# A change to a kernel

A Trainium2 kernel in raw Bass. Each change is traced through the code before it is run; then its result is given, and at the end why.

## The inputs

From the reference program:

~~~python
D_MODEL = 1024
BATCH = 1
SEQ = 512
DEPTH = 1
D_MIX = D_MODEL
N_MIXERS = 4
GROUP_W = D_MIX // N_MIXERS
HEAD_DIM = 64
N_HEADS_G = GROUP_W // HEAD_DIM
SSD_STATE = 128
SSD_CONV = 4
SSD_CHUNK = 128
RWKV_DECAY_LORA = 32
RWKV_A_LORA = 32
RWKV_GATE_LORA = 64
RWKV_GN_EPS = 64e-5
GLA_DK = GROUP_W // 2
GLA_HEAD_K = GLA_DK // N_HEADS_G
GLA_GATE_LORA = 16
GLA_GATE_TAU = 16.0
GLA_CHUNK = 64
MLSTM_CONV = 4
MLSTM_CHUNK = 64
N_EXPERTS = 32
TOP_K = 4
D_EXPERT = D_MODEL
SWIGLU_LIMIT = 7.0
SWIGLU_ALPHA = 1.702
EXPERT_BLOCK = 128
PLE_DIM = 256
DEEPNORM_ALPHA = (2 * DEPTH) ** 0.25
DEEPNORM_BETA = (8 * DEPTH) ** -0.25
LN_EPS = 1e-5
NORM_EPS = 1e-5
SSD_SPLITS = (GROUP_W, GROUP_W, SSD_STATE, SSD_STATE, N_HEADS_G)
RWKV_SPLITS = (GROUP_W, GROUP_W, GROUP_W, RWKV_DECAY_LORA, RWKV_A_LORA, RWKV_GATE_LORA)
GLA_SPLITS = (GLA_DK, GLA_DK, GROUP_W, GLA_GATE_LORA, GROUP_W)
MLSTM_SPLITS = (GROUP_W, GROUP_W, GROUP_W, N_HEADS_G, N_HEADS_G, GROUP_W)
DEPTH_2 = 2
def setup_inputs(seed=0):
    out = dict(first_inputs(seed))
    for name, value in second_inputs(seed + 1).items():
        if name != "x":
            out[name + "_2"] = value
    return out
def setup_inputs(seed=0):
    import zlib
    import numpy as np
    out = dict(_drawn_inputs(seed))
    spreads = {}
    factors = {'mlstm_i_b': 8.0,
     'da_lambda_2': 3.295,
     'da_norm_g_2': 21.443,
     'hg_lb_fwd_2': 8.0,
     'hg_lb_bwd_2': 8.0,
     'hg_norm_g_2': 29.585,
     'conv_b_2': 6.618,
     'mem_2': 3.163,
     'w_mem_kv_2': 3.192}
    for name, (base, spread) in spreads.items():
        noise = np.random.default_rng([zlib.crc32(name.encode()), seed]).standard_normal(out[name].shape)
        drawn = base * np.exp(spread * noise) if base else spread * noise
        out[name] = __import__('jax').numpy.asarray(drawn.astype(out[name].dtype))
    for name, factor in factors.items():
        out[name] = (out[name] * factor).astype(out[name].dtype)
    return out
~~~

## The kernel

This version passes the check below. Parts that the changes do not touch are left out, as marked.

~~~python
from contextlib import ExitStack, contextmanager
import numpy as np
import concourse.bass as bass
from concourse import mybir
F32 = mybir.dt.float32
I32 = mybir.dt.int32
F32R = mybir.dt.float32r
ALU = mybir.AluOpType
ACT = mybir.ActivationFunctionType
AX = mybir.AxisListType
P = 128
S = 512
# ... lines 13 to 18 left out
FT = FF // P
MEM = 256
# ... lines 21 to 206 left out
def project(K, w, n_tiles, kt, high, low, n, out, residual=None, alpha=1.0, ring=4):
# ... lines 208 to 210 left out
    with ExitStack() as ctx:
# ... lines 212 to 214 left out
        acc = K.ps(ctx, "acc", [P, ring, 512])
# ... lines 216 to 305 left out
        self.K.nc.tensor.matmul(self.mu, weight, total, start=True, stop=True).then_inc(self.shift, 1)
# ... lines 307 to 330 left out
        mm = K.nc.tensor.matmul(out[32 * c:32 * c + 32, 0:P], weight, sq[:, c * P:(c + 1) * P], start=False, stop=stop)
    return mm
class Norm:
    def __init__(self, K, x, gain, bias, mu, spare, sq, root, sems, idle, high=None, low=None):
        self.idle = idle
        self.K, self.x, self.gain, self.bias, self.mu, self.spare, self.sq = K, x, gain, bias, mu, spare, sq
# ... lines 337 to 484 left out
        bank = K.ps(ctx, "bank", [P, 4, NT, P])
# ... lines 486 to 516 left out
        self.loaded, (self.w_high, self.w_low, self.product, self.taken), self.stored = sems[3:5], sems[5:9], sems[9:11]
# ... lines 518 to 569 left out
def recurrences(K, U, e, ends, g, bonus, y, memory):
    nc = K.nc
    L = [slice(c * P, (c + 1) * P) for c in range(NT)]
# ... lines 573 to 578 left out
    with ExitStack() as ctx:
# ... lines 580 to 612 left out
        with stage(nc, *names, *MEMORY_SEMS) as (block, *sems):
# ... lines 614 to 855 left out
            def _(act):
# ... lines 857 to 865 left out
                def m_exps(q):
# ... lines 867 to 915 left out
                for q in range(LAST):
# ... lines 917 to 919 left out
                    if q == 2:
                        act.wait_ge(l_var, 1)
                        act.wait_ge(r_scaled, 2)
                        nc.scalar.activation(root[:, :, :], B[:, 3, 0:2 * P].rearrange("p (a b) -> p a b", a=2), ACT.Sqrt,
                                             bias=K.c("eps", P, 0, 1)).then_inc(l_root, 1)
                act.wait_ge(m_summed, LAST)
                nc.scalar.activation(dn[:, :, :], B[:, 0:2, :], ACT.Abs).then_inc(m_abs, 1)
                for q in range(LAST):
# ... lines 928 to 935 left out
                    if q == 5:
                        act.wait_ge(m_var, 1)
                        act.wait_ge(l_scaled, 2)
                        nc.scalar.activation(root[:, :, :], B[:, 0, 0:2 * P].rearrange("p (a b) -> p a b", a=2), ACT.Sqrt,
                                             bias=K.c("eps", P, 0, 1)).then_inc(m_root, 1)
# ... lines 941 to 1135 left out
def opening(K, a, x, y, U, lora, gate_up, g, bonus, e):
    nc = K.nc
    L = [slice(c * P, (c + 1) * P) for c in range(NT)]
# ... lines 1139 to 1145 left out
    with ExitStack() as c1:
# ... lines 1147 to 1175 left out
        py, pz, pzt = ([G[:, 2 * f + i, :].rearrange("p (g t) -> p g t", t=64) for i in range(2)] for f in range(3))
# ... lines 1177 to 1199 left out
        with stage(nc, *names) as (block, *sems):
# ... lines 1201 to 1431 left out
            def _(act):
# ... lines 1433 to 1441 left out
                def after(n):
                    act.wait_ge(product, n + 1)
                    if n == U_TILES - 10:
                        act.wait_ge(bonus_ready, 1)
                        act.wait_ge(turned, 2)
                    if n == U_TILES - 2:
                        act.wait_ge(active, len(CONVS))
                    nc.scalar.activation(U[:, IN_ORDER[n], :], W[:, n % 2, :], ACT.Copy).then_inc(taken, 1)
                    if n + 2 < U_TILES:
                        high_part(n + 2)
# ... lines 1452 to 1496 left out
                nc.scalar.activation(ends[:, :, :, :], ends[:, :, :, :], ACT.Exp).then_inc(exps, 1)
                def gates_in():
                    act.wait_ge(logit, 1)
                    act.wait_ge(mixed, 7)
                    nc.scalar.activation(e[:, 0, :], G[:, 4, :], ACT.Identity, bias=K.col("gla_gate_b")).then_inc(logit_taken, 1)
# ... lines 1502 to 1514 left out
                def gates_log():
                    step.all()
                    nc.scalar.activation(ge, ge, ACT.Ln, bias=1.0).then_inc(gate_logs, 1)
                    nc.scalar.activation(e[:, 1, :], e[:, 1, :], ACT.Ln, bias=1.0).then_inc(gate_logs, 1)
# ... lines 1519 to 1776 left out
def arrival(K, a, x, y, gates, kept, saved, gain, bias):
    nc = K.nc
    with ExitStack() as ctx:
# ... lines 1780 to 1797 left out
        top = K.sb(ctx, "top", [P, NT, 8])
# ... lines 1799 to 1801 left out
        total = K.sb(ctx, "total", [P, NT, 1])
        one = K.sb(ctx, "onehot", [P, NT, TOP_K, EXPERTS])
        total_x = K.sb(ctx, "x_sum", [P, S])
        acc = K.ps(ctx, "acc", [P, 2, S])
        bank = K.ps(ctx, "bank", [P, 2, S])
# ... lines 1807 to 1813 left out
        with stage(nc, *names, *NORM_SEMS) as (block, *sems):
# ... lines 1815 to 1817 left out
            norm = Norm(K, x, gain, bias, mu[:, :], spare[:, :], lambda j: sq[:, j, :], root[:, :], sems[len(names):], bank[:, 0, :])
# ... lines 1819 to 1908 left out
            def _(act):
# ... lines 1910 to 1924 left out
                for k in range(DT):
                    act.wait_ge(turned, k + 1)
                    nc.scalar.activation(xt[:, :, k * P:(k + 1) * P], slots[k % 4].rearrange("p (j m) -> p j m", m=P), ACT.Copy).then_inc(tokens, 1)
                    if k == 2:
                        act.wait_ge(shifted, 1)
                        nc.scalar.activation(ex[:, :, :], ex[:, :, :], ACT.Exp).then_inc(exps, 1)
            @block.vector
            def _(dve):
# ... lines 1933 to 1947 left out
                for n in range(DT):
# ... lines 1949 to 1956 left out
                    nc.vector.scalar_tensor_tensor(x[:, n, :], x[:, n, :], ALPHA1, acc[:, n % 2, :], ALU.mult, ALU.add).then_inc(taken, 1)
# ... lines 1958 to 1968 left out
                nc.vector.tensor_tensor(ex[:, :, :], top[:, :, 0:TOP_K], top[:, :, 0:1].to_broadcast([P, NT, TOP_K]), ALU.subtract).then_inc(shifted, 1)
# ... lines 1970 to 1992 left out
def mixture(K, a, x, gates, kept, saved, gain, shift):
    nc = K.nc
    w, spill, x_rows, y_rows = a["exp_w"], a["expert_rows"], a["x_rows"], a["y_rows"]
    b_in, bias = a["exp_b_down"], a["bias_parts"]
    with ExitStack() as ctx:
# ... lines 1998 to 2004 left out
        top = K.sb(ctx, "top7", [P, 2])
# ... lines 2006 to 2008 left out
        before = K.sb(ctx, "before", [P, NT - 1, EXPERTS])
# ... lines 2010 to 2038 left out
        with stage(nc, *[f"loaded{r}" for r in range(RAW)], "mask_ready", "placed", "few_ready", "number_ready", "g_high", "copied", "gates_turned",
# ... lines 2040 to 2087 left out
            def _(pool):
                def bias_of(e):
                    for g in range(4):
                        pool.dma_start(brow[32 * g:32 * g + 2, :].bitcast(F32),
                                       bias[bass.ds(e, 1), :, g * 512:(g + 1) * 512].rearrange("a b n -> (a b) n")).then_inc(bias_in, 16)
# ... lines 2093 to 2225 left out
            def _(act):
# ... lines 2227 to 2231 left out
                def weighted(e, odd, d):
# ... lines 2233 to 2236 left out
                    nc.scalar.activation(y[:, odd, d * 512:(d + 1) * 512], pd[:, d, :], ACT.Copy, scale=gneg[:, odd:odd + 1]).then_inc(y_ready, 1)
                def gate(e, c):
                    act.wait_ge(used, e * CHUNKS + (4 * c + 2))
                    nc.scalar.activation(rl[:, :], pu[:, 2 * c, :], ACT.Relu, scale=-1.0, bias=top[:, 0:1]).then_inc(relu, 1)
                    act.wait_ge(relu, e * 2 + (c + 1))
                    nc.scalar.activation(sg[:, :], rl[:, :], ACT.Sigmoid, scale=-SWIGLU_ALPHA, bias=top[:, 1:2]).then_inc(sigmoid, 1)
# ... lines 2243 to 2286 left out
            def _(dve):
# ... lines 2288 to 2320 left out
                def pay(e, odd):
                    dve.wait_ge(returned, e + 1)
                    nc.vector.tensor_reduce(gneg[:, odd:odd + 1], pslot[:, 0:2], AX.X, ALU.add, negate=True).then_inc(paid, 1)
# ... lines 2324 to 2375 left out
                nc.vector.memset(top[:, 0:1], SWIGLU_LIMIT).then_inc(ones_ready, 1)
                nc.vector.memset(top[:, 1:2], SWIGLU_LIMIT * SWIGLU_ALPHA).then_inc(ones_ready, 1)
# ... lines 2378 to 2400 left out
class RestOfExperts:
    def __init__(self, K, ctx, sems, over, over_ready, x_in, w, bias, late, out, pu, pd):
        self.nc, self.over, self.over_ready, self.x_in, self.w, self.bias, self.late, self.out, self.pd = K.nc, over, over_ready, x_in, w, bias, late, out, pd
# ... lines 2404 to 2420 left out
    def sync(self, sp, used):
        with self.some(sp):
            sp.wait_ge(used, EXPERTS * CHUNKS)
            sp.dma_start(self.x[:, :, :], self.x_in).then_inc(self.x_loaded, 16)
            with sp.Fori(0, EXPERTS) as e:
                sp.wait_ge(self.added, e * DT + 2)
                sp.dma_start(self.gate[:, :], self.late[bass.ds(e, 1), :].to_broadcast([P, S])).then_inc(self.loaded, 16)
                sp.dma_start(self.brow[:, :], self.bias[bass.ds(e, 1), :]).then_inc(self.loaded, 16)
# ... lines 2429 to 2464 left out
    def scalar(self, act):
        with self.some(act):
            with act.Fori(0, EXPERTS) as e:
                for j in range(FJ):
                    act.wait_ge(self.clipped, e * FJ + (j + 1))
                    self.nc.scalar.activation(self.sg[:, j % 2, :], self.gt[:, j % 2, :], ACT.Sigmoid, scale=SWIGLU_ALPHA).then_inc(self.sigmoid, 1)
# ... lines 2471 to 2501 left out
class Embedding:
    def __init__(self, K, ctx, sems, a, x, gain, bias, acc, bank, mu, spare):
        self.K, self.nc, self.a, self.x, self.acc, self.bank = K, K.nc, a, x, acc, bank
# ... lines 2505 to 2524 left out
        self.norm = Norm(K, x, gain, bias, mu, spare, lambda j: yt[:, j // 2, (j % 2) * S:(j % 2) * S + S], root[:, :], sems[n:], bank[2])
# ... lines 2526 to 2537 left out
    def tensor(self, pe):
        K, nc, x, norm, acc, bank = self.K, self.nc, self.x, self.norm, self.acc, self.bank
# ... lines 2540 to 2600 left out
    def scalar(self, act):
        nc, acc, norm = self.nc, self.acc, self.norm
# ... lines 2603 to 2607 left out
        for t in range(DT):
            act.wait_ge(self.e_made, t + 1)
            nc.scalar.activation(self.e[:, t, :], acc[t % 2], ACT.Copy).then_inc(self.e_taken, 1)
# ... lines 2611 to 2615 left out
        for n in range(DT):
# ... lines 2617 to 2619 left out
            nc.scalar.activation(self.g[:, n % 2, :], acc[n % 2], ACT.Sigmoid).then_inc(self.gate, 1)
# ... lines 2621 to 2695 left out
NTILE = 36
T_FF, T_Q, T_I, T_FB, T_DQ, T_DK, T_DV, T_MX, T_G = 0, 4, 8, 12, 16, 20, 24, 28, 31
OUT_UNITS = [(t, f) for f in (0, 1) for t in range(4)] + [(t, f) for t in range(4, 8) for f in (0, 1)]
def mixers(K, a, layer, x, cs, sn, gain, bias):
# ... lines 2700 to 2702 left out
    with ExitStack() as ctx:
# ... lines 2704 to 2709 left out
        with ExitStack() as c1:
# ... lines 2711 to 2733 left out
            top = K.sb(c1, "top", [P, 2, 2])
            total = K.sb(c1, "total", [P, 2, 2])
            mtop = K.sb(c1, "mtop", [P, 2, 2])
            mtotal = K.sb(c1, "mtotal", [P, 2, 2])
            acc = K.ps(c1, "acc", [P, 2, 512])
# ... lines 2739 to 2744 stand in the diff
            dq, dk, dv = quad["dq"], quad["dk"], quad["dv"]
            dvt, hgate, mx, dout = quad["hff"], quad["hfb"], quad["hq"], quad["sums"]
            prob, mem_kv, mout = quad["z0"], quad["vt"], quad["z1"]
# ... lines 2748 to 2758 left out
            pT = attt[:, 0:1024].rearrange("p (a t q) -> p a t q", a=2, q=P)
            mvt = attt[:, 1024:2048].rearrange("p (t c) -> p t c", t=2)
            kv_k = mem_kv[:, 0:2, :].rearrange("p a (h m) -> p (a h) m", m=MEM)
            kv_v = mem_kv[:, 2:4, :].rearrange("p a (h m) -> p (a h) m", m=MEM)
            att4 = att[:, :, :].rearrange("p c (h t) -> p c h t", t=P)
            kt4 = z[0][:, :, :].rearrange("p c (h m) -> p c h m", m=P)
            vt3, dvt3 = vt, dvt
            probs = prob[:, :, :].rearrange("p (a c) s -> p a c s", a=2)
            mprobs = mem_p[:, :].rearrange("p (a m) -> p a m", m=MEM)
            mT = turned_t[:, :].rearrange("p (a t q) -> p a t q", a=2, q=P)
            flat = lambda t: t[:, :, :].rearrange("p h s -> p (h s)")
            destination = ([kk[0][:, t, :] for t in range(4)] + [q[:, t, :] for t in range(4)] + [hout[:, t, :] for t in range(4)]
                           + [kk[1][:, t, :] for t in range(4)] + [dq[:, t, :] for t in range(4)] + [dk[:, t, :] for t in range(4)]
                           + [dv[:, t, :] for t in range(4)] + [mx[:, t, :] for t in range(3)] + [hgate[:, t, :] for t in range(4)] + [mx[:, 3, :]])
# ... lines 2773 to 2776 left out
            def unit_width(n):
                return D if n < NTILE else 6 * P
            def raw_of(n):
                return ahead[n][0] if n < given else raw[:, n % 3, 0:unit_width(n)]
            def high_of(n):
                return ahead[n][1] if n < given else wh[:, n % 3, 0:unit_width(n)]
            def bank_of(n):
                return L[:, 3, :] if n == 2 else acc[:, n % 2 if n < 30 else 0, :]
            def order(d):
                return list(range(NT - 1, -1, -1)) if d else list(range(NT))
            def half_of(i):
                return 4 << (i - 1)
            def query_side(ap, i, d):
# ... lines 2790 to 2795 left out
            names = ["loaded0", "loaded1", "loaded2", "mem_in", "high_ready", "low_ready", "product", "taken", "lam_prod", "lam_sum",
                     "lam_exp", "own", "lb_diff", "lb_ready", "gate_in", "clamped", "logs", "k_ready", "q_ready", "offset", "decay",
# ... lines 2798 to 2804 stand in the diff
            with stage(nc, *names) as (block, *sems):
                (loaded0, loaded1, loaded2, mem_in, high_ready, low_ready, product, taken, lam_prod, lam_sum,
                 lam_exp, own, lb_diff, lb_ready, gate_in, clamped, logs, k_ready, q_ready, offset, decay,
# ... lines 2808 to 2814 stand in the diff
                early = Early(K, x, 6, K.mu[:, :], K.spare[:, :], lambda j: kk[j // 4][:, j % 4, :], sems[-len(NORM_SEMS) - len(EARLY_SEMS):-len(NORM_SEMS)])
                norm = Norm(K, x, gain, bias, X0[:, :], X1[:, :], lambda j: xsq[j // 4][:, j % 4, :], turned_t[:, 0:P],
                            norm_sems, acc[:, 0, :], high, low)
# ... lines 2818 to 2820 left out
                tile_in = {0: (32, 0), 1: (32, 1), 2: (33, 0), 3: (33, 1), 4: (34, 0), 5: (34, 1), 6: (35, 0), 8: (35, 1)}
                @block.sync
                def _(sp):
# ... lines 2824 to 2827 left out
                    for n in range(2 * given, NTILE + len(OUT_UNITS)):
                        if n >= 3:
                            sp.wait_ge(low_ready, n - 2)
                        if n >= NTILE:
                            t, f = OUT_UNITS[n - NTILE]
# ... lines 2833 to 2838 left out
                        if n == T_MX + 3:
                            sp.wait_ge(chunk_done, 8)
                            sp.dma_start(mem_kv[:, :, :].rearrange("p h (a m) -> p (h a) m", m=MEM), a["mem_kv"][layer]).then_inc(mem_in, 16)
                    for u in range(FIRST_TILES):
                        n = NTILE + len(OUT_UNITS) + u
# ... lines 2844 to 2853 left out
                def _(pe):
# ... lines 2855 to 2893 left out
                    def lam():
                        pe.wait_ge(lam_prod, 1)
                        nc.tensor.matmul(X1[:, 0:2], K.c("ones", 64), pr[:, :], start=True, stop=True).then_inc(lam_sum, 1)
# ... lines 2897 to 2980 left out
                    def rot(i):
                        pe.wait_ge(taken, T_DQ + i + 1)
                        pe.wait_ge(rot_used, i) if i else pe.wait_ge(lam_exp, 1)
                        src = dq if i < 4 else dk
                        nc.tensor.matmul(X1[:, :], K.c("rot"), src[:, i % 4, :], start=True, stop=True).then_inc(rot_done, 1)
                    def turn_dv(t):
# ... lines 2987 to 2993 left out
                        for c in range(NT):
                            mm = nc.tensor.transpose((X1, X0)[t % 2][:, c * P:(c + 1) * P], dv[:, t, c * P:(c + 1) * P], K.c("ident"))
# ... lines 2996 to 3015 left out
                    def scores(n):
                        h, j = steps[n]
                        if n == 0:
                            pe.wait_ge(roped, 8)
                        if n < 2:
                            pe.wait_ge(h_normed, 2 * n + 2)
                        if n >= 2:
                            pe.wait_ge(a_exps, 2 * (n - 1))
                        for c in (0, 1):
                            r = slice(64 * c, 64 * c + 64)
                            mm = nc.tensor.matmul(L[:, 2 * (n % 2) + c, :], dq[r, h, j * P:(j + 1) * P], dk[r, h, :], start=True, stop=True)
                        mm.then_inc(a_scored, 1)
                    def turn(n):
                        pe.wait_ge(a_mixed, n + 1)
# ... lines 3030 to 3046 stand in the diff
                            pe.wait_ge(m_stored, t)
                        else:
                            pe.wait_ge(mem_in, 16)
                            pe.wait_ge(dv_taken, 4)
                        for i in (0, 1):
                            mm = nc.tensor.transpose(X1[:, i * P:(i + 1) * P], kv_v[:, t, i * P:(i + 1) * P], K.c("ident"))
                        mm.then_inc(mv_turned, 1)
                    def d_bank(h):
                        return acc[:, 0, :] if h < 3 else X1[:, :]
                    def d_means(heads):
                        pe.wait_ge(d_squared, heads[-1] + 1)
                        if heads[0] == 0:
                            pe.wait_ge(taken, NTILE)
                        if heads[0] == 2:
                            pe.wait_ge(d_normed, 2)
                        if heads[0] == 3:
                            pe.wait_ge(m_stored, 16)
# ... lines 3064 to 3071 left out
                    def out_unit(i, between=None):
                        n = NTILE + i
# ... lines 3074 to 3076 left out
                        if f == 0:
# ... lines 3078 to 3081 left out
                            elif t in (0, 2):
                                pe.wait_ge(a_exps, 30 + t)
                            else:
                                pe.wait_ge(a_exps, 29 + t)
# ... lines 3086 to 3098 left out
                    def mem_scores(n):
                        h, j = steps[n]
                        if j == 0:
                            pe.wait_ge(taken, (30, 30, 31, NTILE)[h])
                        if n == 0:
                            pe.wait_ge(mem_in, 16)
                        else:
                            pe.wait_ge(m_exps, n)
                        nc.tensor.matmul(acc[:, 1, 0:MEM], mx[:, h, j * P:(j + 1) * P], kv_k[:, h, :], start=True, stop=True).then_inc(m_scored, 1)
                    def mem_turn(n):
                        pe.wait_ge(m_mixed, n + 1)
                        if n:
                            pe.wait_ge(m_stored, n)
                        pe.wait_ge(mv_taken, min(n + 1, H))
                        for t in (0, 1):
                            mm = nc.tensor.transpose(X1[:, t * P:(t + 1) * P], mprobs[:, n % 2, t * P:(t + 1) * P], K.c("ident"))
# ... lines 3115 to 3123 stand in the diff
                        early.pe_start(pe)
                        for j in range(7):
                            early.pe_square(pe, j)
# ... lines 3127 to 3156 left out
                    for i in range(1, 6):
                        if i == 1:
                            K.keep_busy(X0, 512, 512, 512)
                        level(1, i)
                        if i == 5:
                            K.keep_busy(X0, 512, 512)
# ... lines 3163 to 3180 left out
                    turn_dv(3)
                    tile(30)
                    scores(0)
                    scores(1)
# ... lines 3185 to 3201 stand in the diff
                            out_unit(0)
                        if n == 14:
                            d_means((2,))
# ... lines 3205 to 3220 left out
                def _(act):
# ... lines 3222 to 3226 left out
                    def next_part(u):
                        n = NTILE + len(OUT_UNITS) + u
                        act.wait_ge(loaded[n % 3], 16 * ((n - given) // 3) + 16)
                        nc.scalar.activation(next_high[u], next_raw[u], ACT.Copy)
# ... lines 3231 to 3237 stand in the diff
                    def logarithms(d):
                        act.wait_ge(clamped, 2 * d + 2)
                        nc.scalar.activation(b[:, :, :], b[:, :, :], ACT.Ln).then_inc(logs, 1)
                        nc.scalar.activation(z[2][:, :, :], z[2][:, :, :], ACT.Ln, scale=2.0 ** 60).then_inc(logs, 1)
                    def inputs(d):
                        act.wait_ge(clamped, 2 * d + 2)
                        nc.scalar.activation(kk[d][:, :, :], kk[d][:, :, :], ACT.Identity, scale=-1.0, bias=1.0).then_inc(k_ready, 1)
                    def near(d):
                        act.wait_ge(offset, 13 * d + 1)
                        nc.scalar.activation(z[1][:, :, :], z[0][:, :, :], ACT.Exp, scale=-0.5).then_inc(decay, 1)
                        act.wait_ge(decay, 10 * d + 1)
                        nc.scalar.activation(z[0][:, :, :], z[0][:, :, :], ACT.Exp, scale=0.5).then_inc(decay, 1)
                    def far(d, i):
                        zz = z[(i + 1) % 3]
                        act.wait_ge(offset, 13 * d + 1 + 2 * i)
                        nc.scalar.activation(zz[:, :, :], zz[:, :, :], ACT.Exp).then_inc(decay, 1)
                    def from_start(d):
                        act.wait_ge(matched, 14 * d + 10)
                        nc.scalar.activation(z[1][:, :, :], b[:, :, :], ACT.Exp).then_inc(decay, 1)
                    def to_end(d):
                        act.wait_ge(offset, 13 * d + 13)
                        nc.scalar.activation(z[2][:, :, :], z[2][:, :, :], ACT.Exp).then_inc(decay, 1)
                        nc.scalar.activation(ends[:, :, :], ends[:, :, :], ACT.Exp).then_inc(decay, 1)
                    def values(t):
                        act.wait_ge(v_turned, t + 1)
                        nc.scalar.activation(vt3[:, :, t * P:(t + 1) * P], X0[:, :].rearrange("p (c m) -> p c m", m=P), ACT.Copy).then_inc(v_taken, 1)
                    def keys(d, h):
                        bank = (L[:, 0, :], L[:, 1, :], X0[:, :], L[:, 0, :])[h]
# ... lines 3266 to 3271 left out
                    def dv_values(t):
                        act.wait_ge(dv_turned, t + 1)
                        nc.scalar.activation(dvt3[:, :, t * P:(t + 1) * P], (X1, X0)[t % 2][:, :].rearrange("p (c m) -> p c m", m=P),
                                             ACT.Copy).then_inc(dv_taken, 1)
                    def exps(n):
                        act.wait_ge(a_max, n + 1)
                        if n >= 2:
# ... lines 3279 to 3294 stand in the diff
                            act.wait_ge(h_normed, 4)
                        nc.scalar.activation(dsq[:, h % 2, :], dout[:, h, :], ACT.Square).then_inc(d_squared, 1)
                    def d_sqrt(i):
                        act.wait_ge(d_mean, i + 1)
                        src = (acc[:, 0, 0:2 * P], acc[:, 0, 0:P], X1[:, 0:P])[i]
                        dst = dsd[:, (0, 2, 3)[i]:(2, 3, 4)[i], :]
                        nc.scalar.activation(dst, src.rearrange("p (h t) -> p h t", t=P), ACT.Sqrt, scale=1.0 / share ** 2, bias=eps[:, 1:2]).then_inc(d_root, 1)
                    def mem_values(t):
                        act.wait_ge(mv_turned, t + 1)
                        nc.scalar.activation(mvt[:, :, t * P:(t + 1) * P], X1[:, 0:MEM].rearrange("p (c m) -> p c m", m=P), ACT.Copy).then_inc(mv_taken, 1)
                    def mem_exps(n):
                        act.wait_ge(m_max, n + 1)
# ... lines 3307 to 3313 stand in the diff
                            act.wait_ge(m_summed, n - 1)
# ... lines 3315 to 3322 stand in the diff
                        norm.act_early(act, xsq[0][:, 0, :])
                    else:
# ... lines 3325 to 3340 left out
                    nc.scalar.activation(neglam[:, :], X1[:, 0:2], ACT.Exp).then_inc(lam_exp, 1)
# ... lines 3342 to 3399 left out
                    nc.scalar.activation(hsd, L[:, 0, :], ACT.Sqrt, bias=eps[:, 0:1]).then_inc(h_root, 1)
# ... lines 3401 to 3403 left out
                    after(30)
                    exps(0)
                    mem_values(0)
# ... lines 3407 to 3428 stand in the diff
                            d_square(0)
                            d_square(1)
# ... lines 3431 to 3436 left out
                        if n == 11:
                            for h in (0, 1):
                                y_high(mout[:, h, :], 4 + h)
                        if n == 12:
                            d_square(2)
                        if n == 13:
                            act.wait_ge(a_scored, 16)
                            for h in (0, 1):
                                act.wait_ge(d_normed, h + 1)
                                y_high(dout[:, h, :], 8 + h)
                            y_high(mout[:, 2, :], 6)
# ... lines 3448 to 3450 left out
                    high_part(NTILE + 3)
                    act.wait_ge(m_stored, 16)
                    y_high(mout[:, 3, :], 7)
                    act.wait_ge(d_normed, 3)
                    y_high(dout[:, 2, :], 10)
                    d_sqrt(2)
                    high_part(NTILE + 4)
                    act.wait_ge(d_normed, H)
                    y_high(dout[:, 3, :], 11)
                    for i in range(5, len(OUT_UNITS)):
                        high_part(NTILE + i)
# ... lines 3462 to 3472 left out
                def _(dve):
# ... lines 3474 to 3577 left out
                    def state(d, i):
                        c = order(d)[i]
                        bank = (L[:, 0, :], L[:, 1, :], X0[:, :])[i]
# ... lines 3581 to 3595 left out
                    def rope(i):
# ... lines 3597 to 3600 left out
                        nc.vector.tensor_tensor(turned_t[:, :], X1[:, :], sn[:, :], ALU.mult).then_inc(rot_used, 1)
                        step(nc.vector.tensor_tensor(o, o, cs[:, :], ALU.mult))
                        dve.wait_ge(rot_used, i + 1)
                        nc.vector.tensor_tensor(o, o, turned_t[:, :], ALU.add).then_inc(roped, 1)
                        dve.wait_ge(roped, i + 1)
                    def maxima(n):
# ... lines 3607 to 3614 stand in the diff
                        p0, p1 = probs[:, n % 2, 0, :], probs[:, n % 2, 1, :]
                        step.go(nc.vector.tensor_scalar(total[:, n % 2, 1:2], total[:, n % 2, 1:2], neglam[:, 0:1], None, ALU.mult))
                        step(nc.vector.tensor_scalar(p0, p0, total[:, n % 2, 0:1], None, ALU.mult))
                        nc.vector.scalar_tensor_tensor(p0, p1, total[:, n % 2, 1:2], p0, ALU.mult, ALU.add).then_inc(a_mixed, 1)
                    def mem_maxima(n):
# ... lines 3620 to 3627 stand in the diff
                        nc.vector.tensor_scalar(mprobs[:, n % 2, :], mprobs[:, n % 2, :], mtotal[:, n % 2, 0:1], None, ALU.mult).then_inc(m_mixed, 1)
                    def h_norm(h):
# ... lines 3630 to 3639 left out
                    def d_norm(h):
                        dve.wait_ge(d_spread, h + 1)
                        spread = acc[:, 0, :] if h < 3 else X1[:, :]
                        nc.vector.scalar_tensor_tensor(dout[:, h, :], dout[:, h, :], K.col("da_norm_g_2", layer), spread, ALU.mult, ALU.mult).then_inc(d_normed, 1)
# ... lines 3644 to 3646 left out
                    def out_take(t):
                        dve.wait_ge(product, NTILE + OUT_UNITS.index((t, 1)) + 1)
# ... lines 3649 to 3768 left out
                        h_norm(h)
                    low_part(31)
# ... lines 3771 to 3785 stand in the diff
                            low_part({1: 34, 3: 35, 5: 36, 9: 37}[n])
                        if n in (7, 8):
# ... lines 3788 to 3795 left out
                        if n == 12:
                            d_norm(1)
                            for h in (0, 1):
                                y_low(mout[:, h, :], 4 + h, 4 + h)
                        if n == 14:
                            for h in (0, 1):
                                y_low(dout[:, h, :], 8 + h, 6 + h)
                            y_low(mout[:, 2, :], 6, 8)
                            low_part(NTILE + 2)
                    d_recip(1)
                    low_part(NTILE + 3)
                    y_low(mout[:, 3, :], 7, 9)
                    d_norm(2)
                    y_low(dout[:, 2, :], 10, 10)
                    d_recip(2)
                    low_part(NTILE + 4)
                    d_norm(3)
                    y_low(dout[:, 3, :], 11, 11)
                    for i in range(5, len(OUT_UNITS)):
                        low_part(NTILE + i)
# ... lines 3816 to 3826 left out
                    for t in (6, 7):
                        dve.wait_ge(product, NTILE + OUT_UNITS.index((t, 1)) + 1)
# ... lines 3829 to 3831 left out
def feed_forward(K, a, layer, x, gain, bias):
# ... lines 3833 to 3838 left out
    with ExitStack() as ctx:
# ... lines 3840 to 3852 left out
        total = K.sb(ctx, "x_sum", [P, S])
        ps = K.ps(ctx, "ps", [P, 2, 2, S])
        acc = K.ps(ctx, "acc", [P, 2, S])
        with stage(nc, "loaded0", "loaded1", "loaded2", "high_ready", "low_ready", "product", "centre", "sides", "silu", "full", "done",
# ... lines 3857 to 3859 left out
            norm = Norm(K, x, gain, bias, K.mu[:, :], K.spare[:, :], None, cv[:, 0, 0:P], sems[13 + len(EARLY_SEMS):], ps[:, 0, 0, :], high, low)
# ... lines 3861 to 3949 left out
            def _(act):
# ... lines 3951 to 3963 left out
                def middle(n, g):
                    act.wait_ge(product, 2 * n + g + 1)
                    o = n + FT * g
                    nc.scalar.activation(cv[:, g, :], ps[:, n % 2, g, :], ACT.Identity, bias=K.cols[:, bcol + o:bcol + o + 1],
                                         scale=K.cols[:, wcol + 2 * FT + o:wcol + 2 * FT + o + 1]).then_inc(centre, 1)
# ... lines 3969 to 3993 left out
            def _(dve):
# ... lines 3995 to 4010 left out
                def take(t):
                    dve.wait_ge(product, UP + 2 * t + 2)
                    dve.wait_ge(norm.biased, t + 1)
                    nc.vector.scalar_tensor_tensor(x[:, t, :], x[:, t, :], ALPHA2, acc[:, t % 2, :], ALU.mult, ALU.add).then_inc(taken, 1)
# ... lines 4015 to 4082 left out
def scratch(nc, a):
# ... lines 4084 to 4086 left out
    a["bias_parts"] = nc.dram_tensor("bias_parts", (EXPERTS, 2, 2 * FE), F32, kind="Internal").ap()
    a["mem_kv"] = nc.dram_tensor("mem_kv", (2, P, MEM_TILES, MEM), F32, kind="Internal").ap()
    a["mixture_in"] = nc.dram_tensor("mixture_in", (P, DT, S), F32, kind="Internal").ap()
def build(nc, a, out):
    scratch(nc, a)
    with ExitStack() as ctx:
        const = ctx.enter_context(nc.sbuf_tensor("const", [P, CONST_W], F32))
        cols = ctx.enter_context(nc.sbuf_tensor("cols", [P, COLS_W], F32))
# ... lines 4095 to 4112 left out
~~~

## The check

Each version is built for the chip and then run in the instruction-level simulator with its race detector on. The run must end, and the outputs must be finite and agree with the reference within bounds. A version can fail by a data race, a semaphore race, a deadlock, NaN or inf, wrong values, a read of memory that it has not written, or a refusal by the build. The simulator fills memory that was never written with NaN and refuses most reads of bytes that still belong to an earlier tile.

## Change 1, to the kernel above

~~~diff
--- before.py
+++ after.py
@@ -2739,6 +2739,7 @@
             L = K.ps(c1, "lev", [P, 4, 512])
             X0 = K.mu
             X1 = K.spare
+            sums_out, mem_sums_out = X1[:, 0:P], X1[:, P:2 * P]
             kk = [quad["hff"], quad["hfb"]]
             q, b, att, vt, hout = quad["hq"], quad["sums"], quad["att"], quad["vt"], quad["hout"]
             z = [quad["z0"], quad["z1"], quad["z2"]]
@@ -2798,7 +2799,7 @@
                      "decayed", "matched", "kept", "v_turned", "v_taken", "k_turned", "k_taken", "contrib", "state_ready",
                      "chunk_done", "put_f", "put_b", "cleared", "rot_done", "rot_used", "roped", "dv_turned", "dv_taken",
                      "h_squared", "h_mean", "h_root", "h_inverse", "h_spread", "d_inverse", "d_spread", "g_ready", "h_normed", "h_gated", "a_scored", "a_max", "a_exps", "a_mixed", "a_turned",
-                     "a_gathered", "a_summed", "a_stored", "m_scored", "m_max", "m_exps", "m_mixed", "m_turned", "m_gathered",
+                     "a_gathered", "a_stored", "m_scored", "m_max", "m_exps", "m_mixed", "m_turned", "m_gathered",
                      "m_summed", "m_stored", "d_squared", "d_mean", "d_root", "d_normed",
                      "mv_turned", "mv_taken", "yh_ready", "yl_ready", "eps_ready", "w_taken", "positions_in",
                      "turned", "rope_ready", "lev_cleared"] + EARLY_SEMS + NORM_SEMS
@@ -2808,7 +2809,7 @@
                  decayed, matched, kept, v_turned, v_taken, k_turned, k_taken, contrib, state_ready,
                  chunk_done, put_f, put_b, cleared, rot_done, rot_used, roped, dv_turned, dv_taken,
                  h_squared, h_mean, h_root, h_inverse, h_spread, d_inverse, d_spread, g_ready, h_normed, h_gated, a_scored, a_max, a_exps, a_mixed, a_turned,
-                 a_gathered, a_summed, a_stored, m_scored, m_max, m_exps, m_mixed, m_turned, m_gathered,
+                 a_gathered, a_stored, m_scored, m_max, m_exps, m_mixed, m_turned, m_gathered,
                  m_summed, m_stored, d_squared, d_mean, d_root, d_normed,
                  mv_turned, mv_taken, yh_ready, yl_ready, eps_ready, w_taken, positions_in,
                  turned, rope_ready, lev_cleared), norm_sems = sems[:-len(NORM_SEMS) - len(EARLY_SEMS)], sems[-len(NORM_SEMS):]
@@ -3030,17 +3031,17 @@
                         if n == 0:
                             pe.wait_ge(dv_taken, 4)
                         if n:
-                            pe.wait_ge(a_stored, n)
+                            pe.wait_ge(a_gathered, n)
                         for t in range(NT):
                             mm = nc.tensor.transpose(X0[:, t * P:(t + 1) * P], probs[:, n % 2, 0, t * P:(t + 1) * P], K.c("ident"))
                         mm.then_inc(a_turned, 1)
                     def sums(n):
                         h, j = steps[n]
                         pe.wait_ge(a_gathered, n + 1)
+                        pe.wait_ge(m_gathered, n + 1)
                         for t in range(NT):
-                            mm = nc.tensor.matmul(X0[:, 0:P], dvt3[:, t, h * P:(h + 1) * P], pT[:, n % 2, t, :],
+                            nc.tensor.matmul(sums_out, dvt3[:, t, h * P:(h + 1) * P], pT[:, n % 2, t, :],
                                                   start=(t == 0), stop=(t == NT - 1))
-                        mm.then_inc(a_summed, 1)
                     def turn_mem(t):
                         if t:
                             pe.wait_ge(mv_taken, t)
@@ -3115,9 +3116,8 @@
                         mm.then_inc(m_turned, 1)
                     def mem_sums(n):
                         h, j = steps[n]
-                        pe.wait_ge(m_gathered, n + 1)
                         for t in (0, 1):
-                            mm = nc.tensor.matmul(X1[:, 0:P], mvt[:, t, h * P:(h + 1) * P], mT[:, n % 2, t, :],
+                            mm = nc.tensor.matmul(mem_sums_out, mvt[:, t, h * P:(h + 1) * P], mT[:, n % 2, t, :],
                                                   start=(t == 0), stop=(t == 1))
                         mm.then_inc(m_summed, 1)
                     def squares():
@@ -3185,17 +3185,18 @@
                     turn_mem(0)
                     mem_scores(0)
                     tile(31)
+                    mem_scores(1)
                     for n in range(16):
+                        if n + 2 < 16:
+                            scores(n + 2)
                         turn(n)
+                        if n + 2 < 16:
+                            mem_scores(n + 2)
                         if 1 <= n < H:
                             turn_mem(n)
-                        if n + 2 < 16:
-                            scores(n + 2)
+                        mem_turn(n)
                         if n in tile_in:
                             tile(*tile_in[n])
-                        mem_turn(n)
-                        if n + 1 < 16:
-                            mem_scores(n + 1)
                         if n == 9:
                             d_means((0, 1))
                         if n == 13:
@@ -3231,7 +3232,8 @@
                     def take(n):
                         act.wait_ge(product, n + 1)
                         func = ACT.Sigmoid if n < T_Q else ACT.Copy
-                        nc.scalar.activation(destination[n], bank_of(n), func).then_inc(taken, 1)
+                        scale = 0.125 if T_DQ <= n < T_DK else P ** -0.5 if T_MX <= n < T_G or n == NTILE - 1 else 1.0
+                        nc.scalar.activation(destination[n], bank_of(n), func, scale=scale).then_inc(taken, 1)
                     def after(n):
                         take(n)
                         high_part(n + 3)
@@ -3279,16 +3281,16 @@
                             act.wait_ge(a_turned, n - 1)
                         for c in (0, 1):
                             nc.scalar.activation(probs[:, n % 2, c, :], L[:, 2 * (n % 2) + c, :], ACT.Exp, bias=top[:, n % 2, c:c + 1],
-                                                 scale=0.125, accum_out=total[:, n % 2, c:c + 1]).then_inc(a_exps, 1)
+                                                 accum_out=total[:, n % 2, c:c + 1]).then_inc(a_exps, 1)
                     def gather(n):
                         act.wait_ge(a_turned, n + 1)
                         if n >= 2:
-                            act.wait_ge(a_summed, n - 1)
+                            act.wait_ge(m_summed, n - 1)
                         nc.scalar.activation(pT[:, n % 2, :, :], X0[:, :].rearrange("p (t q) -> p t q", q=P), ACT.Copy).then_inc(a_gathered, 1)
                     def store(n):
                         h, j = steps[n]
-                        act.wait_ge(a_summed, n + 1)
-                        nc.scalar.activation(dout[:, h, j * P:(j + 1) * P], X0[:, 0:P], ACT.Copy).then_inc(a_stored, 1)
+                        act.wait_ge(m_summed, n + 1)
+                        nc.scalar.activation(dout[:, h, j * P:(j + 1) * P], sums_out, ACT.Copy).then_inc(a_stored, 1)
                     def d_square(h):
                         act.wait_ge(a_stored, NT * (h + 1))
                         if h == 0:
@@ -3307,7 +3309,7 @@
                         if n >= 2:
                             act.wait_ge(m_turned, n - 1)
                         nc.scalar.activation(mprobs[:, n % 2, :], acc[:, 1, 0:MEM], ACT.Exp, bias=mtop[:, n % 2, 0:1],
-                                             scale=P ** -0.5, accum_out=mtotal[:, n % 2, 0:1]).then_inc(m_exps, 1)
+                                             accum_out=mtotal[:, n % 2, 0:1]).then_inc(m_exps, 1)
                     def mem_gather(n):
                         act.wait_ge(m_turned, n + 1)
                         if n >= 2:
@@ -3315,8 +3317,7 @@
                         nc.scalar.activation(mT[:, n % 2, :, :], X1[:, 0:MEM].rearrange("p (t q) -> p t q", q=P), ACT.Copy).then_inc(m_gathered, 1)
                     def mem_store(n):
                         h, j = steps[n]
-                        act.wait_ge(m_summed, n + 1)
-                        nc.scalar.activation(mout[:, h, j * P:(j + 1) * P], X1[:, 0:P], ACT.Copy).then_inc(m_stored, 1)
+                        nc.scalar.activation(mout[:, h, j * P:(j + 1) * P], mem_sums_out, ACT.Copy).then_inc(m_stored, 1)
                     def y_high(src, t):
                         nc.scalar.activation(y_high_tile(t), src, ACT.Copy).then_inc(yh_ready, 1)
                     if layer:
@@ -3407,22 +3408,20 @@
                     exps(1)
                     mem_exps(0)
                     after(31)
+                    mem_exps(1)
                     for n in range(16):
                         gather(n)
                         if 1 <= n < H:
                             mem_values(n)
-                        if n not in tile_in:
-                            mem_gather(n)
+                        mem_gather(n)
                         if n + 2 < 16:
                             exps(n + 2)
-                        if n in tile_in:
-                            mem_gather(n)
-                            if tile_in[n][1]:
-                                after(tile_in[n][0])
+                        if n in tile_in and tile_in[n][1]:
+                            after(tile_in[n][0])
                         store(n)
                         mem_store(n)
-                        if n + 1 < 16:
-                            mem_exps(n + 1)
+                        if n + 2 < 16:
+                            mem_exps(n + 2)
                         if n == 6:
                             nc.scalar.activation(hgate[:, :, :], hgate[:, :, :], ACT.Silu).then_inc(g_ready, 1)
                         if n == 8:
@@ -3607,8 +3606,7 @@
                         dve.wait_ge(a_scored, n + 1)
                         if n >= 2:
                             dve.wait_ge(a_exps, 2 * (n - 1))
-                        step(nc.vector.tensor_reduce(top[:, n % 2, 0:2], L[:, 2 * (n % 2):2 * (n % 2) + 2, :], AX.X, ALU.max, negate=True))
-                        nc.vector.tensor_scalar(top[:, n % 2, 0:2], top[:, n % 2, 0:2], 0.125, None, ALU.mult).then_inc(a_max, 1)
+                        nc.vector.tensor_reduce(top[:, n % 2, 0:2], L[:, 2 * (n % 2):2 * (n % 2) + 2, :], AX.X, ALU.max, negate=True).then_inc(a_max, 1)
                     def mix(n):
                         dve.wait_ge(a_exps, 2 * (n + 1))
                         step(nc.vector.reciprocal(total[:, n % 2, 0:2], total[:, n % 2, 0:2]))
@@ -3620,8 +3618,7 @@
                         dve.wait_ge(m_scored, n + 1)
                         if n >= 2:
                             dve.wait_ge(m_exps, n - 1)
-                        step(nc.vector.tensor_reduce(mtop[:, n % 2, 0:1], acc[:, 1, 0:MEM], AX.X, ALU.max, negate=True))
-                        nc.vector.tensor_scalar(mtop[:, n % 2, 0:1], mtop[:, n % 2, 0:1], P ** -0.5, None, ALU.mult).then_inc(m_max, 1)
+                        nc.vector.tensor_reduce(mtop[:, n % 2, 0:1], acc[:, 1, 0:MEM], AX.X, ALU.max, negate=True).then_inc(m_max, 1)
                     def mem_mix(n):
                         dve.wait_ge(m_exps, n + 1)
                         step(nc.vector.reciprocal(mtotal[:, n % 2, 0:1], mtotal[:, n % 2, 0:1]))
@@ -3771,15 +3768,17 @@
                     maxima(0)
                     maxima(1)
                     mix(0)
+                    mem_maxima(0)
+                    mem_mix(0)
                     low_part(32)
-                    mem_maxima(0)
+                    mem_maxima(1)
                     for n in range(16):
-                        mem_mix(n)
                         if n + 2 < 16:
                             maxima(n + 2)
+                            mem_maxima(n + 2)
                         if n + 1 < 16:
                             mix(n + 1)
-                            mem_maxima(n + 1)
+                            mem_mix(n + 1)
                         if n == 0:
                             low_part(33)
                         if n in (1, 3, 5, 9):
~~~

### Trace

1. The hunks in order.
- New names `sums_out = X1[:, 0:P]` and `mem_sums_out = X1[:, P:2 * P]`, both in the PSUM tensor `X1`.
- `a_summed` leaves the name list and the tuple.
- `turn` waits `a_gathered >= n` in place of `a_stored >= n`. `sums` gains `m_gathered >= n + 1`, writes `sums_out` in place of `X0[:, 0:P]` and increments nothing.
- `mem_sums` loses its wait and writes `mem_sums_out`.
- TensorE order: `mem_scores(1)` after `tile(31)`; in the loop `scores(n + 2)`, `turn(n)`, `mem_scores(n + 2)`, `turn_mem`, `mem_turn(n)`, `tile`.
- `take` gains a scale: 0.125 for tiles 16 to 19, `P ** -0.5` for 28 to 30 and 35.
- `exps` and `mem_exps` lose their scale. `gather` and `store` wait on `m_summed`. `mem_store` loses its wait.
- ScalarE order: `mem_exps(1)` after `after(31)`, `mem_exps(n + 2)` at the end of trip n.
- `maxima` and `mem_maxima` lose the multiply; the reduce now increments `a_max` and `m_max`.
- VectorE order: `mem_maxima(0)`, `mem_mix(0)`, `low_part(32)`, `mem_maxima(1)`; in the loop `maxima(n + 2)`, `mem_maxima(n + 2)`, `mix(n + 1)`, `mem_mix(n + 1)`.

2. Do the scales reach the right tiles? `destination` lists dq at 16 to 19, `mx[:, t, :]` for t below 3 at 28 to 30, hgate at 31 to 34, and `mx[:, 3, :]` at 35. With `T_DQ` 16, `T_DK` 20, `T_MX` 28, `T_G` 31 and `NTILE - 1` 35 the conditions select exactly dq and mx. `rope` is linear in its input, so scores arrive scaled and the negated maximum is the bias wanted. The operands stay legal: a PSUM source, an SBUF destination and an immediate scale.

3. One name and one tuple entry are removed, so the counts still match. All four users of `a_summed` (`sums`, `gather`, `store`, the tuple) are rewritten in the diff.

4. `X0` in the attention loop. After the change only `turn` writes it and `gather` reads it. `turn(1)` waits `a_gathered >= 1`, which the copy in `gather(0)` increments on completion; `turn(15)` waits 15. That closes the overwrite. For `pT[:, n % 2]`, `gather(2)` waits `m_summed >= 1`, raised by the last matmul of `mem_sums(0)`. The calls of `sums(n)` and `mem_sums(n)` are context lines not printed. With `sums` first, the Trainium skill, "PSUM — Partial Sum Buffer", states that matmuls start and complete in program order, so `m_summed` also covers `sums`.

5. The two groups in the one bank `X1`. `sums` runs four matmuls from `start=True` to `stop`, then `mem_sums` opens with `start=(t == 0)`. That start clears the written-bits of the bank but not the data, and the first group is finished by then, so `sums_out` keeps its sum. `sums(n)` waits `m_gathered >= n + 1`, so the read of `X1[:, 0:MEM]` by `mem_gather(n)` is complete. `store(n)` waits `m_summed >= n + 1`, and `mem_store(n)` follows it on the ScalarE queue, which the same page calls strict FIFO, so it starts behind that wait. `mem_turn(n + 1)` waits `m_stored >= n + 1` before writing `X1` again. `a_stored` is not waited for there; the cover of the read in `store(n)` is only the later increment on the same engine, which stays an open point behind step 7.

6. The memory-score bank. `mem_scores(n)` writes `acc[:, 1, 0:MEM]` for every n, with no `n % 2` slot, after `pe.wait_ge(m_exps, n)`. `mem_maxima(n)` reads it after `m_scored >= n + 1`; `mem_exps(n)` reads it after `m_max >= n + 1`. The chain is scores(n), maxima(n), exps(n), scores(n + 1), and `m_exps >= n` guards the bank against a data race. The question is whether the new queue positions allow this chain to advance.

7. Prologue and first trip by hand.
- TensorE `mem_scores(0)` gives `m_scored` 1. VectorE `mem_maxima(0)` gives `m_max` 1. ScalarE `mem_exps(0)` gives `m_exps` 1. `mem_mix(0)` gives `m_mixed` 1.
- TensorE `tile(31)`, then `mem_scores(1)`: h is 0, j is 1 if `steps` runs over h then j, and it waits `m_exps >= 1`, which is met. `m_scored` is 2.
- VectorE `low_part(32)`, `mem_maxima(1)`: `m_max` 2. ScalarE `after(31)`, `mem_exps(1)`: `m_exps` 2. The bodies of `tile` and `low_part` are not printed.
- Trip 0, TensorE: `scores(2)` waits `a_exps >= 2`, met by `exps(0)`. `turn(0)` waits `a_mixed >= 1` from `mix(0)`. `mem_scores(2)` waits `m_exps >= 2`, met; `m_scored` 3. `mem_turn(0)` waits `m_mixed >= 1` and `mv_taken >= 1`, both met. `tile(32, 0)`, then the sums.
- Trip 0, VectorE: `maxima(2)`, `mem_maxima(2)` (`m_max` 3), `mix(1)`, `mem_mix(1)` (needs `m_exps >= 2`).
- Trip 0, ScalarE: `gather(0)`, `mem_gather(0)`, `exps(2)`, `store(0)`, `mem_store(0)`, `mem_exps(2)`, which waits `m_max >= 3` and `m_turned >= 1`; `m_exps` 3.

8. Trip 1 and later. TensorE `scores(3)` waits `a_exps >= 4`, `turn(1)` waits `a_mixed >= 2`, `mem_scores(3)` waits `m_exps >= 3` from the end of ScalarE trip 0, which depends only on TensorE trip 0. VectorE `maxima(3)`, `mem_maxima(3)` needs `m_scored >= 4`, then `mix(2)` needs `a_exps >= 6` from ScalarE trip 0. `turn(n)` needs `mix(n)` of VectorE trip n − 1, behind `mem_maxima(n + 1)`, which needs `mem_scores(n + 1)` of TensorE trip n − 1. No cycle forms among these waits.

9. The `taken` wait in `mem_scores`: at `j == 0` it needs `(30, 30, 31, NTILE)[h]`. n = 4 needs 30 and n = 8 needs 31; `after(30)` precedes the loop, giving 31. n = 12 needs 36 and is now issued in trip 10; `after(35)` runs in trip 8. All met. The overwrite of `mprobs[:, n % 2]` by `mem_exps(n + 2)` waits `m_turned >= n + 1`, from `mem_turn(n)`. `mtop` slot n % 2 is rewritten after `m_exps >= n - 1`.

10. Who else uses `acc[:, 1]`? `bank_of(n)` gives `acc[:, 0, :]` for n of 30 and above, so tiles 31 to 35 avoid it. `d_bank` uses `acc[:, 0]` and `X1`. The last score write, `mem_scores(15)`, moves to trip 13, and `mem_exps(15)` to the end of ScalarE trip 13, both earlier than before. `out_unit(0)` in trip 13 has a bank and waits that are partly left out; its position relative to the last memory-score read has moved only towards more slack. `d_means((3,))` waits `m_stored >= 16` before `X1`.

11. `turn_mem(n)` for n from 1 to 3 writes `X1` after `mv_taken >= n` and `m_stored >= n`. ScalarE reaches `mem_store(n - 1)` in trip n − 1, and `mem_values(n)` precedes `mem_gather(n)`; `mem_turn(n)` waits `mv_taken >= n + 1`. Consistent.

12. Weighing. Scales land on dq and mx, the wait graph has no cycle on the printed lines, and the single score bank stays guarded by `pe.wait_ge(m_exps, n)`. The riskiest new access is the read of `sums_out` by `store(n)` against the next write to `X1`; the closing line is `pe.wait_ge(m_stored, n)`, raised by the ScalarE instruction directly after that read on a FIFO queue. A remaining possibility is a race report there or at `mtotal`. The forecast is a pass.

Verdict before the run: it passes the check (chance of passing: 66 in 100).

### Result

The version passed the check. It also gave the right result on a Trainium2 chip.

## Why change 1 passed

A near version failed with a data race:

~~~text
PsumBankConflict: PSUM bank conflict (core 0): DVE READ(acc_181) and the earlier PE WRITE(acc_181) both use PSUM bank 3, partitions 0-31, and nothing orders them: the earlier instruction is PE instruction #9745 and engine DVE is only synchronized with PE instructions through #9744.
Prior Instruction I-10068 :  PE Matmult out=[dt.float32@acc_181_set+768:[[1024, 128], [1, 256]]] in=[dt.float32@vt_165_set:[[2048, 128], [1, 256]], dt.float32@hq_157_set+128:[[2048, 128], [1, 128]]] start_tensor_calc=True stop_tensor_calc=True tile_size=(128, 128) tile_position=(0, 0)  update:S[m_scored]++1
[cut]
~~~

From that version to this one (the hunks that bear on the fault; 13 others are left out):

~~~diff
--- before.py
+++ after.py
@@ -2784,6 +2784,4 @@
             def bank_of(n):
                 return L[:, 3, :] if n == 2 else acc[:, n % 2 if n < 30 else 0, :]
-            def mem_bank(n):
-                return acc[:, 1, n % 2 * MEM:n % 2 * MEM + MEM]
             def order(d):
                 return list(range(NT - 1, -1, -1)) if d else list(range(NT))
@@ -3108,11 +3104,11 @@
                         if n == 0:
                             pe.wait_ge(mem_in, 16)
-                        if n >= 2:
-                            pe.wait_ge(m_exps, n - 1)
-                        nc.tensor.matmul(mem_bank(n), mx[:, h, j * P:(j + 1) * P], kv_k[:, h, :], start=True, stop=True).then_inc(m_scored, 1)
+                        else:
+                            pe.wait_ge(m_exps, n)
+                        nc.tensor.matmul(acc[:, 1, 0:MEM], mx[:, h, j * P:(j + 1) * P], kv_k[:, h, :], start=True, stop=True).then_inc(m_scored, 1)
                     def mem_turn(n):
                         pe.wait_ge(m_mixed, n + 1)
                         if n:
-                            pe.wait_ge(m_gathered, n)
+                            pe.wait_ge(m_stored, n)
                         pe.wait_ge(mv_taken, min(n + 1, H))
                         for t in (0, 1):
@@ -3192,6 +3185,6 @@
                     turn_mem(0)
                     mem_scores(0)
+                    tile(31)
                     mem_scores(1)
-                    tile(31)
                     for n in range(16):
                         if n + 2 < 16:
@@ -3626,6 +3619,5 @@
                         if n >= 2:
                             dve.wait_ge(m_exps, n - 1)
-                        step(nc.vector.tensor_reduce(mtop[:, n % 2, 0:1], mem_bank(n), AX.X, ALU.max, negate=True))
-                        nc.vector.tensor_scalar(mtop[:, n % 2, 0:1], mtop[:, n % 2, 0:1], P ** -0.5, None, ALU.mult).then_inc(m_max, 1)
+                        nc.vector.tensor_reduce(mtop[:, n % 2, 0:1], acc[:, 1, 0:MEM], AX.X, ALU.max, negate=True).then_inc(m_max, 1)
                     def mem_mix(n):
                         dve.wait_ge(m_exps, n + 1)
~~~

The fragile place is the memory-score bank `acc[:, 1]`, since the change issues `mem_scores` two trips ahead. It stays right through `pe.wait_ge(m_exps, n)`, taken for every n above 0. `mem_exps(n - 1)` waits `m_max >= n`, which the reduce in `mem_maxima(n - 1)` raises on completion. Both readers have therefore finished before TensorE writes the bank again.

The near version split the bank by address with `mem_bank(n)`, waited only `if n >= 2`, and issued `mem_scores(1)` directly after `mem_scores(0)`. The message's matmul writes `acc_181_set+768` with row 1024, which is 512 + 256, or `acc[:, 1, 256:512]`. It reads `hq_157_set+128` and raises `m_scored`, so it is `mem_scores(1)`. The VectorE instruction is cut from the message. It is likely the reduce of `mem_maxima(0)` on `acc[:, 1, 0:256]`, whose wait `m_scored >= 1` covers #9744 and not #9745.

The columns are disjoint, but the bank is the same. The rule comes from the Trainium skill, "PSUM — Partial Sum Buffer": two engines must be kept apart per bank and quadrant, not per address, or the chip raises a collision error. The message applies the same rule. The near version on a chip: not run. The early `mem_scores(1)` also stands in the passing version, behind `m_exps >= 1`.

The trace in hindsight. The forecast was right. Step 6 decided it, by finding one score bank guarded by `pe.wait_ge(m_exps, n)`; step 12 ranked another access as riskiest.

Step 8 is false in "depends only on TensorE trip 0": `mem_exps(2)` also waits `m_max >= 3` and `exps(2)` waits `a_max >= 3`, both from VectorE trip 0. No cycle results.

Steps 4, 5 and 7 rested on unprinted calls of `sums` and `mem_sums`, and step 10's "more slack" for `out_unit(0)` on left-out lines. The `mtotal` doubt closes in the code: `m_turned >= n - 1` follows `m_mixed`. The race detector reported nothing at `store(n)`, whose printed cover is a later ScalarE increment such as `m_stored`, and the chip run gave right values.

To carry over. When a TensorE write to PSUM is issued earlier in a pipeline, check that its wait follows every ScalarE and VectorE reader of the whole bank, first trips included. Two column halves of one bank do not make a double buffer.
